# A change to a kernel

A Trainium2 kernel in Tile. Each change is traced through the code before it is run; then its result is given, and at the end why.

## The inputs

From the reference program:

~~~python
D_MODEL = 1024
BATCH = 1
SEQ = 1024
DEPTH = 1
PLE_DIM = 256
MLA_HEADS = 8
QK_NOPE = 64
QK_ROPE = 32
V_HEAD = 64
Q_LORA = 384
KV_LORA = 256
ROPE_THETA = 10000.0
Q_BLOCK = 128
SSM_WIDTH = 512
SSM_GROUP = 16
SSM_GROUPS = SSM_WIDTH // SSM_GROUP
SSM_STATE = 64
DT_MIN = 1e-3
DT_MAX = 1e-1
D_FF = 2816
LN_EPS = 1e-5
RMS_EPS = 1e-6
ALPHA = (2.0 * DEPTH) ** 0.25
BETA = (8.0 * DEPTH) ** -0.25
MLA_WIDTH = MLA_HEADS * V_HEAD
SPLIT_POINTS = (Q_LORA,
                Q_LORA + KV_LORA,
                Q_LORA + KV_LORA + QK_ROPE,
                Q_LORA + KV_LORA + QK_ROPE + SSM_WIDTH,
                Q_LORA + KV_LORA + QK_ROPE + SSM_WIDTH + D_MODEL)
IN_COLS = Q_LORA + KV_LORA + QK_ROPE + SSM_WIDTH + 2 * D_MODEL
kernel_name = "hybrid_mla_s5_macaron_deepnorm_encoder"
_first_inputs = setup_inputs
_narrow_inputs = setup_inputs
~~~

The reference program's inputs, by name, type and shape:

~~~text
x: float32 [1, 1024, 1024]
p: float32 [1, 1, 1024, 256]
ffn1_w1: float32 [1, 1024, 2816]
ffn1_w3: float32 [1, 1024, 2816]
ffn1_w2: float32 [1, 2816, 1024]
ln1_g: float32 [1, 1024]
ln1_b: float32 [1, 1024]
w_in: float32 [1, 1024, 3232]
q_norm_g: float32 [1, 384]
kv_norm_g: float32 [1, 256]
w_uq: float32 [1, 384, 8, 96]
w_uk: float32 [1, 256, 8, 64]
w_uv: float32 [1, 256, 8, 64]
w_o_attn: float32 [1, 512, 1024]
ssm_lam_re_f: float32 [1, 32, 64]
ssm_lam_im_f: float32 [1, 32, 64]
ssm_log_dt_f: float32 [1, 32]
ssm_b_re_f: float32 [1, 32, 64, 16]
ssm_b_im_f: float32 [1, 32, 64, 16]
ssm_c_re_f: float32 [1, 32, 16, 64]
ssm_c_im_f: float32 [1, 32, 16, 64]
ssm_lam_re_b: float32 [1, 32, 64]
ssm_lam_im_b: float32 [1, 32, 64]
ssm_log_dt_b: float32 [1, 32]
ssm_b_re_b: float32 [1, 32, 64, 16]
ssm_b_im_b: float32 [1, 32, 64, 16]
ssm_c_re_b: float32 [1, 32, 16, 64]
ssm_c_im_b: float32 [1, 32, 16, 64]
ssm_d: float32 [1, 32, 16]
w_glu: float32 [1, 512, 512]
w_o_ssm: float32 [1, 512, 1024]
w_out: float32 [1, 1024, 1024]
ln2_g: float32 [1, 1024]
ln2_b: float32 [1, 1024]
ffn2_w1: float32 [1, 1024, 2816]
ffn2_w3: float32 [1, 1024, 2816]
ffn2_w2: float32 [1, 2816, 1024]
ln3_g: float32 [1, 1024]
ln3_b: float32 [1, 1024]
ple_w_proj: float32 [1, 256, 1024]
ple_w_gate: float32 [1, 1024, 1024]
ln4_g: float32 [1, 1024]
ln4_b: float32 [1, 1024]
~~~

## The kernel

This version passes the check below. Parts that the changes do not touch are left out, as marked.

~~~python
from contextlib import ExitStack
from itertools import chain
import concourse.bass as bass
from concourse import mybir
from concourse.masks import make_identity
from concourse._compat import with_exitstack
F32 = mybir.dt.float32
F32R = mybir.dt.float32r
BF16 = mybir.dt.bfloat16
I32 = mybir.dt.int32
AF = mybir.ActivationFunctionType
ALU = mybir.AluOpType
AX = mybir.AxisListType
PSUM = bass.MemoryType.PSUM
DRAM = bass.MemoryType.DRAM
ALPHA = 2.0 ** 0.25
LN_EPS = 1e-5
RMS_EPS = 1e-6
D = 1024
NF = 22
HEADS = 8
SCALE = 96.0 ** -0.5
CH = 3
HB = 3
RAW = 4
NP = NF // 2
DUOS = [(p, min(2, NP - p)) for p in range(0, NP, 2)]
@with_exitstack
def layer_kernel(ctx, tc, A):
    nc = tc.nc
    enter = ctx.enter_context
    V, S, G, PE = nc.vector, nc.scalar, nc.gpsimd, nc.tensor
    cst = enter(tc.tile_pool(name="cst", bufs=1))
    wts = enter(tc.tile_pool(name="wts", bufs=3))
    xts = enter(tc.tile_pool(name="xts", bufs=4))
    sml = enter(tc.tile_pool(name="sml", bufs=4))
    dram = enter(tc.tile_pool(name="dram", bufs=1, space=DRAM))
    pup = enter(tc.tile_pool(name="pup", bufs=2, space=PSUM))
    pdn = enter(tc.tile_pool(name="pdn", bufs=4, space=PSUM))
    idt = cst.tile([128, 128], F32, name="idt")
    make_identity(nc, idt)
    def split(src, hi, lo):
        a = S.activation(hi, src, AF.Copy)
        return a, V.tensor_tensor(out=lo, in0=src, in1=hi.bitcast(F32), op=ALU.subtract)
    def load_raw(src, n=1024, note=None):
        raw = wts.tile([128, n], F32, tag="raw", bufs=RAW, name="raw")
        dma = nc.sync.dma_start(raw, src)
        if note is not None:
            note.append(dma)
        return raw
    def wload(src, tag="u", pool=None, bufs=None, n=1024):
        pool = pool or wts
        raw = load_raw(src, n)
        hi = pool.tile([128, n], F32R, tag=tag if tag == "v" else tag + "h", bufs=bufs, name="whi")
        lo = pool.tile([128, n], F32R, tag=tag if tag == "v" else tag + "l", bufs=bufs, name="wlo")
        split(raw, hi, lo)
        return hi, lo
    def mm3(out, pairs):
        n, last = 0, 3 * len(pairs) - 1
        for (ah, al), (bh, bl) in pairs:
            for a, b in ((ah, bh), (ah, bl), (al, bh)):
                PE.matmul(out, lhsT=a, rhs=b, start=(n == 0), stop=(n == last))
                n += 1
    def xtiles():
        hi = [xts.tile([128, 8, 512], F32R, tag="x", name="xhi") for _ in range(2)]
        lo = [xts.tile([128, 8, 512], F32R, tag="x", name="xlo") for _ in range(2)]
        return hi, lo
    def up(ps, w, xT, h):
        wh, wl = w
        mm3(ps, [((wh[:, k * 128:k * 128 + 128], wl[:, k * 128:k * 128 + 128]),
                  (xT[0][h][:, k, :], xT[1][h][:, k, :])) for k in range(8)])
    def up_pair(ps, ws, xT, h):
        for k in range(8):
            ks = slice(k * 128, k * 128 + 128)
            for p, (wh, wl) in zip(ps, ws):
                for i, (a, b) in enumerate(((wh, xT[0]), (wh, xT[1]), (wl, xT[0]))):
                    PE.matmul(p, lhsT=a[:, ks], rhs=b[h][:, k, :],
                              start=(k == 0 and i == 0), stop=(k == 7 and i == 2))
    def ln_params(t, g, b):
        for i, src in enumerate((g, b)):
            nc.sync.dma_start(t[:, i, :], src.to_broadcast([128, D]))
        return t[:, 0, :], t[:, 1, :]
    def layer_norm(a, sums, gt, bt, pool, out=None):
        nm, sq, v, y, rs = [sml.tile([128, 1], F32, tag=f"ln{i}", name=f"ln{i}") for i in range(5)]
        V.tensor_scalar(out=nm, in0=sums[:, 0:1], scalar1=sums[:, 1:2], scalar2=-1.0 / D,
                        op0=ALU.add, op1=ALU.mult)
        scratch = pool.tile([128, 1024], BF16, tag="s", bufs=2, name="scr")
        S.activation(scratch, a, AF.Square, bias=nm, accum_out=sq)
        V.tensor_scalar(out=v, in0=sq, scalar1=1.0 / D, scalar2=LN_EPS, op0=ALU.mult, op1=ALU.add)
        S.activation(sq, v, AF.Sqrt)
        V.reciprocal(y, sq)
        V.tensor_tensor(out=sq, in0=y, in1=y, op=ALU.mult)
        V.tensor_tensor(out=sq, in0=sq, in1=v, op=ALU.mult)
        V.tensor_scalar(out=sq, in0=sq, scalar1=-0.5, scalar2=1.5, op0=ALU.mult, op1=ALU.add)
        V.tensor_tensor(out=rs, in0=y, in1=sq, op=ALU.mult)
        cs = [slice(0, 1024)] if out is None else [slice(c, c + 512) for c in (0, 512)]
        for c in cs:
            V.scalar_tensor_tensor(out=a[:, c], in0=a[:, c], scalar=nm, in1=gt[:, c], op0=ALU.add, op1=ALU.mult)
        for c in cs:
            V.scalar_tensor_tensor(out=a[:, c], in0=a[:, c], scalar=rs, in1=bt[:, c], op0=ALU.mult, op1=ALU.add)
            if out is not None:
                nc.sync.dma_start(out[:, c], a[:, c])
    def transpose_in(a, j, xT, late):
        hi, lo = xT
        h, c = divmod(j, 4)
        cs = slice(c * 128, c * 128 + 128)
        n = 4 if late else 8
        for k0 in range(0, 8, n):
            t = (pdn if late else pup).tile([128, n * 128], F32, tag="dn" if late else "up", name="tln")
            for k in range(n):
                PE.transpose(t[:, k * 128:k * 128 + 128], a[:, (k0 + k) * 128:(k0 + k) * 128 + 128], idt)
            split(t.rearrange("p (k n) -> p k n", k=n), hi[h][:, k0:k0 + n, cs], lo[h][:, k0:k0 + n, cs])
    def blocks_of(xa, tb, tc_, td):
        a, b = slice(0, 4), slice(4, 8)
        return {1: [t[:, a, :] for t in xa], 2: [t[:, b, :] for t in xa],
                6: [t[:, a, :] for t in tb], 5: [t[:, b, :] for t in tb],
                7: [t[:, a, :] for t in tc_], 3: [t[:, b, :] for t in tc_],
                4: [td[:, a, :], td[:, b, :]]}
    def turned(srcs):
        t = pup.tile([128, 512 * len(srcs)], F32, tag="up", name="tln")
        for i, src in enumerate(srcs):
            for k in range(4):
                PE.transpose(t[:, i * 512 + k * 128:i * 512 + k * 128 + 128], src[:, k * 128:k * 128 + 128], idt)
        return t.rearrange("p (k n) -> p k n", n=128)
    def transpose_blocks(a, j, X):
        (xa, _, tc_, td), c = X, j % 4
        cs = slice(c * 128, c * 128 + 128)
        t = turned((a[j][:, 0:512], a[j][:, 512:1024]))
        if j < 4:
            split(t, xa[0][:, :, cs], xa[1][:, :, cs])
            return
        split(t[:, 0:4, :], td[:, 0:4, cs], td[:, 4:8, cs])
        split(t[:, 4:8, :], tc_[0][:, 4:8, cs], tc_[1][:, 4:8, cs])
    def differences(b11, b21, b12, b22):
        V.tensor_tensor(out=b22, in0=b22, in1=b12, op=ALU.subtract)
        V.tensor_tensor(out=b12, in0=b12, in1=b11, op=ALU.subtract)
        V.tensor_tensor(out=b11, in0=b22, in1=b11, op=ALU.add)
        V.tensor_tensor(out=b21, in0=b21, in1=b11, op=ALU.subtract)
    behind_splits = []
    def norm_in(steps, acc, gt, bt, xT, pool, done=None, lag=3, blocks=False):
        ready = []
        def bring(late):
            j = ready.pop(0)
            if blocks:
                transpose_blocks(acc, j, xT)
            else:
                transpose_in(acc[j], j, xT, late)
            if done:
                done(j)
        def finish(n=8):
            while ready and n:
                bring(True)
                n -= 1
        for j, sums in steps:
            with ExitStack() as after:
                for i in behind_splits:
                    after.enter_context(tc.issue_after(i.ins))
                layer_norm(acc[j], sums, gt, bt, pool)
            ready.append(j)
            if len(ready) > lag and ready[0] < 4:
                bring(False)
        return finish
    def down(acc, hs, ws, first, last):
        for j in range(8):
            sums = sml.tile([128, 2], F32, tag="sums", bufs=8, name="sums")
            for n in range(2):
                js, ns = slice(j * 128, j * 128 + 128), slice(n * 512, n * 512 + 512)
                p = pdn.tile([128, 512], F32, tag="dn", name="pd")
                mm3(p, [((h[0][:, js], h[1][:, js]), (w[0][:, ns], w[1][:, ns]))
                        for h, w in zip(hs, ws)])
                a = acc[j][:, ns]
                if first or last:
                    V.scalar_tensor_tensor(out=a, in0=a, scalar=ALPHA if first else 1.0, in1=p,
                                           op0=ALU.mult, op1=ALU.add,
                                           accum_out=sums[:, n:n + 1] if last else None)
                else:
                    V.tensor_tensor(out=a, in0=a, in1=p, op=ALU.add)
            yield j, sums
    def prod(out, a, b, first):
        n = 0
        for k in range(4):
            ks = slice(k * 128, k * 128 + 128)
            for x, y in ((a[0], b[0]), (a[0], b[1]), (a[1], b[0])):
                PE.matmul(out, lhsT=x[:, ks], rhs=y[:, k, :], start=(first and n == 0), stop=(n == 11),
                          skip_group_check=True)
                n += 1
    def slabs_in(src, p):
        return load_raw(src[p]), load_raw(src[p + NP])
    def sums_of(fp, r1, r2, hl=None):
        l, r = slice(0, 512), slice(512, 1024)
        if hl is None:
            hl = [wts.tile([128, 1024], F32R, tag=t, name=n) for t, n in (("uh", "whi"), ("ul", "wlo"))]
            split(r1, *hl)
        c = fp.tile([128, 1024], F32, tag="v", bufs=4, name="c")
        V.tensor_tensor(out=c[:, r], in0=r2[:, l], in1=r2[:, r], op=ALU.add)
        V.tensor_tensor(out=c[:, l], in0=c[:, r], in1=r1[:, l], op=ALU.subtract)
        sh, sl = [wts.tile([128, 1024], F32R, tag=t, name=n) for t, n in (("uh", "shi"), ("ul", "slo"))]
        split(c, sh, sl)
        V.tensor_tensor(out=r2[:, l], in0=r1[:, l], in1=r2[:, l], op=ALU.subtract)
        th, tl = [fp.tile([128, 1024], F32R, tag="v", bufs=4, name=n) for n in ("thi", "tlo")]
        split(r2, th, tl)
        V.tensor_tensor(out=r1[:, l], in0=r1[:, r], in1=c[:, l], op=ALU.subtract)
        f = fp.tile([128, 1024], F32R, tag="v", bufs=4, name="fhl")
# ... lines 204 to 207 left out
    def plain(B, ws, half, row, s):
        u, g = [pdn.tile([128, 512], F32, tag="dn", name=n) for n in ("pu", "pg")]
# ... lines 210 to 219 left out
        V.scalar_tensor_tensor(out=s, in0=s, scalar=0.5, in1=g, op0=ALU.mult, op1=ALU.mult)
    def ffn_up(fp, X, w1, w3, hd, first):
        l, r = slice(0, 512), slice(512, 1024)
        def big(name):
            return fp.tile([128, 1024], F32, tag="a", bufs=8, name=name)
        def product(A, B, left, right, d21, begun):
            x, z = begun
            y = pup.tile([128, 512], F32, tag="up", name="py")
# ... lines 228 to 239 left out
        def banks():
            return [pdn.tile([128, 512], F32, tag="dn", name=n) for n in ("px", "pz")]
        def start(A, B):
            x, z = banks()
            prod(x, A[1], B[1], True)
            prod(z, A[2], B[2], True)
            return x, z
        def finish(p, s1, s2):
            c1, c2 = big("c1"), big("c2")
            V.tensor_tensor(out=c1[:, l], in0=s1[:, r], in1=s2[:, r], op=ALU.add)
            V.tensor_tensor(out=c1[:, r], in0=c1[:, l], in1=s1[:, l], op=ALU.subtract)
            V.tensor_tensor(out=c2[:, l], in0=s1[:, l], in1=s1[:, r], op=ALU.subtract)
            V.tensor_tensor(out=c2[:, r], in0=s2[:, l], in1=c1[:, r], op=ALU.subtract)
            for i, t in ((1, s1[:, l]), (2, s2[:, l]), (4, s2[:, r]), (5, c1[:, l]), (6, c1[:, r]),
                         (7, c2[:, l]), (3, c2[:, r])):
                nc.sync.dma_start(hd[i - 1][p // 2][:, p % 2, :], t)
        s0, ends = first()
        for p in range(1, NP):
# ... lines 258 to 268 left out
            def times(x):
                V.scalar_tensor_tensor(out=s2[:, l], in0=s2[:, l], scalar=0.5, in1=x, op0=ALU.mult, op1=ALU.mult)
            product(A3, X, e1, e2, times, start(A3, X))
            V.scalar_tensor_tensor(out=s1, in0=s1, scalar=0.5, in1=e1, op0=ALU.mult, op1=ALU.mult)
            V.scalar_tensor_tensor(out=s2[:, r], in0=s2[:, r], scalar=0.5, in1=e2[:, r],
                                   op0=ALU.mult, op1=ALU.mult)
            finish(p, s1, s2)
    def ffn_down(fp, acc, x0, hd, w2, homes, hs):
        W, ends = {}, {}
        sums = [sml.tile([128, 2], F32, tag="sums", bufs=8, name="sums") for _ in range(8)]
        def block(i, q):
            p, n = DUOS[q]
            t, o = (W[i], p) if p < 8 else (ends[i[0]], 3 * i[1] + p - 8)
            return t[:, o:o + n, :]
        def fetch(i):
            if i[0] not in ends:
                ends[i[0]] = homes["end", i[0]]("w2e", F32)
            W[i] = homes[i]("w2w", F32)
            for q in range(len(DUOS)):
                p, n = DUOS[q]
                behind(lambda: nc.sync.dma_start(block(i, q), w2[i[0], i[1]][:, p:p + n, :]))
        def behind(load):
            if hs:
                with tc.issue_after(hs[-1].ins):
                    load()
            else:
                load()
        X = [pdn.tile([128, 512], F32, tag="dn", name="pd") for _ in range(4)]
        follows = {1: 5, 5: 6, 6: 3, 3: 7, 7: 2, 2: 4}
        ahead = None
        def hload(i, q):
            n = DUOS[q][1] * 512
            return load_raw(hd[i - 1][q].rearrange("p a b -> p (a b)")[:, 0:n], n, hs)
        def add(out, j, n, ps, first, last):
            a = acc[j][:, n * 512:n * 512 + 512]
            if first or last:
                V.scalar_tensor_tensor(out=a, in0=a, scalar=ALPHA if first else 1.0, in1=ps, op0=ALU.mult, op1=ALU.add,
                                       accum_out=sums[j][:, n:n + 1] if last else None)
            else:
                V.tensor_tensor(out=a, in0=a, in1=ps, op=ALU.add)
        b11, b12, b21, b22 = (0, 0), (0, 1), (1, 0), (1, 1)
        stages = ((1, 0, True, [(0, 0, True, False)]), (5, 1, True, [(4, 1, True, False)]),
                  (6, 0, False, [(0, 1, True, False)]), (3, 1, False, [(0, 1, False, True)]),
                  (7, 0, False, [(4, 1, False, True)]), (2, 1, True, [(0, 0, False, True)]),
                  (4, 0, False, [(4, 0, True, True)]))
        want = {1: b11, 5: b12, 6: b22, 2: b21}
        right = {1: b11, 5: b11, 6: b11, 3: b22, 7: b12, 2: b21, 4: b11}
        less = {5: (b12, b11), 6: (b22, b11), 7: (b22, b12), 4: (b21, b11)}
        for i, bank, fresh, reads in stages:
            if i == 1:
                fetch(want[i])
            if bank == 1 and fresh:
                yy = [pup.tile([128, 1024], F32, tag="up", name="pdy") for _ in range(2)]
                Y = [t[:, c:c + 512] for t in yy for c in (0, 512)]
            P = Y if bank else X
            held = []
            for q, (p, n) in enumerate(DUOS):
                if q == 0:
                    h = ahead or hload(i, 0)
                else:
                    h = hload(i, q)
                if q == len(DUOS) - 1 and i != 4:
                    ahead = hload(follows[i], 0)
                if q == 2 and i != 4 and follows[i] in want:
                    fetch(want[follows[i]])
                if q == 4 and i in (1, 5):
                    for j in range(4):
                        behind(lambda: nc.sync.dma_start(acc[j + (i == 5) * 4], x0[j + (i == 5) * 4]))
                w = block(right[i], q)
                if i in less:
                    x, y = (block(b, q) for b in less[i])
                    V.tensor_tensor(out=w, in0=x, in1=y, op=ALU.subtract)
                hh, hl = [wts.tile([128, 1024], F32R, tag=t, name=o) for t, o in (("uh", "hh"), ("ul", "hl"))]
                wh, wl = [fp.tile([128, 1024], F32R, tag="v", bufs=4, name=o) for o in ("wh", "wl")]
                split(h[:, 0:n * 512], hh[:, 0:n * 512], hl[:, 0:n * 512])
                last = split(w, *[t[:, 0:n * 512].rearrange("p (a b) -> p a b", a=n) for t in (wh, wl)])
                held.append((p, n, hh, hl, wh, wl))
                if i == 4 and 0 < q < 5:
                    behind_splits[:] = last
                    yield q - 1, sums[q - 1]
                    behind_splits.clear()
                if i == 4 and q == 4:
                    continue
                def part(t, first_p=held[0][0]):
                    for p, n, hh, hl, wh, wl in held:
                        for a in range(n):
                            ts = slice(a * 512 + t * 128, a * 512 + t * 128 + 128)
                            ws = slice(a * 512, a * 512 + 512)
                            for m, (x, y) in enumerate(((hh, wh), (hh, wl), (hl, wh))):
                                PE.matmul(P[t], lhsT=x[:, ts], rhs=y[:, ws], start=(fresh and p + a == 0 and m == 0),
                                          stop=(p + a == NP - 1 and m == 2), skip_group_check=True)
                for t in range(4):
                    part(t)
                    if q == len(DUOS) - 1:
                        for j, nn, first, last in reads:
                            add(None, j + t, nn, P[t], first, last)
                        if i == 4:
                            yield 4 + t, sums[4 + t]
                held = []
    def tok(t):
        return t.rearrange("(p j) d -> j p d", j=8)
    gad = dram.tile([8, 128, 1024], F32, name="gad")
    gbd = dram.tile([8, 128, 1024], F32, name="gbd")
    mbd = dram.tile([8, 128, 1024], F32, name="mbd")
    latd = dram.tile([6, 128, 1024], F32, name="latd")
    rmsd = dram.tile([2, 1, 1024], F32, name="rmsd")
    ud = dram.tile([4, 128, 1024], F32, name="ud")
    zd = dram.tile([4, 128, 1024], F32, name="zd")
    def half(state, h):
        for w, p in zip(*state):
            up(p[:, h * 512:h * 512 + 512], w, x1T, h)
    def begin(jobs):
        state = ([wload(A[src][m]) for src, m, _, _ in jobs],
                 [pup.tile([128, 1024], F32, tag="up", name="pg") for _ in jobs])
        half(state, 0)
        return state
    def project(ev, jobs, state=None):
        state = state or begin(jobs)
        half(state, 1)
        for (_, m, func, dst), p in zip(jobs, state[1]):
            o = ev.tile([128, 1024], F32, tag="ev", bufs=2, name="og")
            S.activation(o, p, func)
            nc.sync.dma_start(dst[m], o)
        return o
    gates = ([("w_gb", m, AF.Sigmoid, gbd) for m in range(8)]
             + [("w_ga", m, AF.Sigmoid, gad) for m in range(8)])
    x1d = dram.tile([8, 128, 1024], F32, name="x1d")
    def xx(name, dt=F32R, shape=(128, 8, 512)):
        return xts.tile(list(shape), dt, tag="x", name=name)
    hd = dram.tile([7, 6, 128, 2, 512], F32, name="hd")
    with tc.tile_pool(name="f1", bufs=1, reuse_waits="tile") as fp:
        def fx(name, dt=F32R, shape=(128, 8, 512)):
            return fp.tile(list(shape), dt, tag="x", bufs=3, name=name)
# ... lines 402 to 404 left out
        def first1():
            ws = []
            for name in ("ffn1_w1", "ffn1_w3"):
                raw = load_raw_tile()
                hl = [wts.tile([128, 1024], F32R, tag=t, name=n) for t, n in (("uh", "whi"), ("ul", "wlo"))]
                ws.append((raw, hl, A[name][0]))
            def part(c):
                for raw, (hi, lo), src in ws:
                    nc.sync.dma_start(raw[:, c], src[:, c])
                    split(raw[:, c], hi[:, c], lo[:, c])
            raws = [[None] * 4, [None] * 4]
            def bring(h, kp):
                raw = raws[h][kp] = fp.tile([128, 2, 512], F32, tag="a", bufs=8, name="rawx")
                for i in range(2):
                    nc.sync.dma_start(raw[:, i], A["xT"][h, :, 2 * kp + i, :])
                return raw
# ... lines 421 to 430 left out
            for kp in range(4):
                bring(1, kp)
            more.append([fp.tile([128, 1024], F32R, tag="v", bufs=4, name=n) for n in ("whi", "wlo")])
            split(r2, *more[1])
# ... lines 435 to 450 left out
            for row, s in ((1, s2), (0, s1)):
                last.append(plain(X1, w, 1, row, s[:, r]))
                next(last[-1]), next(last[-1])
            for _ in last[0]:
# ... lines 455 to 457 left out
            def ends():
                for _ in last[1]:
                    pass
                for kp in range(2):
                    split(raws[0][kp + 2], td[:, 2 * kp:2 * kp + 2], td[:, 2 * kp + 4:2 * kp + 6])
            return (s1, s2), ends
        def load_raw_tile():
            return wts.tile([128, 1024], F32, tag="raw", bufs=RAW, name="raw")
        ffn_up(fp, X1, A["ffn1_w1"], A["ffn1_w3"], hd, first1)
        acc = [fp.tile([128, 1024], F32, tag="a", bufs=8, name="acc") for _ in range(8)]
        homes = {(0, 0): fx, ("end", 0): fx, (0, 1): xx, (1, 1): xx, ("end", 1): xx, (1, 0): xx}
        hs = []
        dn = ffn_down(fp, acc, tok(A["x"]), hd, A["ffn1_w2"], homes, hs)
        def spill(j):
            nc.sync.dma_start(x1d[j], acc[j])
        first = next(dn)
        with tc.issue_after(hs[-8].ins):
            ln = ln_params(fx("ln", F32, (128, 2, 1024)), A["ln1_g"], A["ln1_b"])
        x1T = xtiles()
        finish = norm_in(chain([first], dn), acc, *ln, x1T, fp, spill, 2)
        us = [wload(A["w_u"][m]) if m < 3 else wload(A["w_u"][m], "v", fp, 4) for m in range(4)]
        for h in range(2):
            if h == 0:
                ps = [t[:, c:c + 512] for t in [pup.tile([128, 1024], F32, tag="up", name="pu") for _ in range(2)]
                      for c in (0, 512)]
            else:
                ps = [pdn.tile([128, 512], F32, tag="dn", name="pu") for _ in range(4)]
            for c in (0, 256) if h == 0 else (None,):
                for w, p in zip(us, ps):
                    if c is None:
                        up(p, w, x1T, h)
                    else:
                        mm3(p[:, c:c + 256], [(tuple(t[:, k * 128:k * 128 + 128] for t in w),
                                               tuple(t[0][:, k, c:c + 256] for t in x1T)) for k in range(8)])
            if h == 0:
                finish()
            for m, p in enumerate(ps):
                o = fp.tile([128, 512], F32, tag="s", bufs=2, name="ou")
                S.activation(o, p, AF.Copy)
                nc.sync.dma_start(ud[m][:, h * 512:h * 512 + 512], o)
    def latents(ev, tp):
        ones = tp.tile([128, 1], F32, name="ones")
        V.memset(ones, 1.0)
        def t(i, shape=(128, 512)):
            return tp.tile(list(shape), F32, tag=("WTr", "WTi", "M")[i], bufs=2, name="r")
        def squares(i, m0, n):
            tot = [t(0), t(0)]
            for m in range(m0, m0 + n):
                o = project(ev, [("w_lat", m, AF.Copy, latd)])
                for h in range(2):
                    sq = tot[h] if m == m0 else t(1)
                    S.activation(sq, o[:, h * 512:h * 512 + 512], AF.Square)
                    if m > m0:
                        last = V.tensor_tensor(out=tot[h], in0=tot[h], in1=sq, op=ALU.add)
            return tot, last
        def roots(i, n, tot):
            p = pdn.tile([128, 512], F32, tag="dn", name="pms")
            for j in range(8):
                PE.matmul(p[:, j:j + 1], lhsT=tot[j // 4][:, j % 4 * 128:j % 4 * 128 + 128], rhs=ones,
                          start=True, stop=True)
            v, s, y = [sml.tile([128, 8], F32, tag=f"rms{k}", bufs=2, name="rms") for k in range(3)]
            V.tensor_scalar(out=v, in0=p[:, 0:8], scalar1=1.0 / (128 * n), scalar2=RMS_EPS,
                            op0=ALU.mult, op1=ALU.add)
            S.activation(s, v, AF.Sqrt)
            V.reciprocal(y, s)
            V.tensor_tensor(out=s, in0=y, in1=y, op=ALU.mult)
            V.tensor_tensor(out=s, in0=s, in1=v, op=ALU.mult)
            V.tensor_scalar(out=s, in0=s, scalar1=-0.5, scalar2=1.5, op0=ALU.mult, op1=ALU.add)
            V.tensor_tensor(out=y, in0=y, in1=s, op=ALU.mult)
            nc.sync.dma_start(rmsd[i].rearrange("a (j p) -> p (a j)", j=8), y)
        q, _ = squares(0, 0, 3)
        kv, last = squares(1, 3, 2)
        roots(0, 3, q)
        project(ev, [("w_lat", 5, AF.Copy, latd)])
        roots(1, 2, kv)
        return last
    def attention(ap, ssm_out, second):
        Ps, qs, vts, pts, wq = {}, {}, {}, {}, []
        ap.tile([128, 1024], F32, tag="P", bufs=3, name="P0")
        tab = ap.tile([128, 1024], F32, name="tab")
        kt = [[ap.tile([128, 1024], F32R, name=f"k{e}{i}") for i in range(2)] for e in range(2)]
# ... lines 539 to 549 left out
        def values(hd):
            w = wload(A["w_uv"][hd // 4], n=512)
            vt = bp.tile([128, 8, 512], F32R, tag="vt", bufs=1, name="vt")
            for j in range(8):
                p = pdn.tile([128, 512], F32, tag="dn", name="pv")
                js = slice(j * 128, j * 128 + 128)
                mm3(p[:, 0:256], [((ckv[k][0][:, js], ckv[k][1][:, js]),
                                   tuple(t[:, k * 256:k * 256 + 256] for t in w)) for k in range(2)])
                v4 = vt[:, j, :].rearrange("p (a b c) -> p a b c", a=2, b=4)
                split(p[:, 0:256].rearrange("p (a b c) -> p a b c", a=2, b=2),
                      v4[:, :, 0:4:3, :], v4[:, :, 1:3, :])
            vts[hd // 4] = vt
        def keys(pr):
            w = wload(A["w_uk"][pr], n=256)
            for h in range(2):
                sl = slice(h * 512, h * 512 + 512)
                p = pdn.tile([128, 512], F32, tag="dn", name="pk")
                mm3(p, [(tuple(t[:, k * 128:k * 128 + 128] for t in w),
                         (ckv[k][0][:, sl], ckv[k][1][:, sl])) for k in range(2)])
                for R, d in ((even, kt[0]), (odd, kt[1])):
                    r = R["nope"]
                    split(p[r], d[0][r, sl], d[1][r, sl])
        def queries(hd, h):
            e = hd % 2
            R = (even, odd)[e]
            if h == 0:
                wq[:] = wload(A["w_uq"][hd], n=384)
                qs[hd] = [ap.tile([128, 1024], F32R, tag=t, bufs=2, name=t) for t in ("qh", "ql")]
# ... lines 578 to 582 left out
            p = pdn.tile([128, 512], F32, tag="dn", name="pq")
            mm3(p, [(tuple(t[:, k * 128:k * 128 + 128] for t in wq),
                     (cq[k][0][:, sl], cq[k][1][:, sl])) for k in range(3)])
            t = ap.tile([128, 512], F32, tag="qt", bufs=2, name="qt")
# ... lines 587 to 593 left out
        def weights(i):
# ... lines 595 to 599 left out
            p = pup.tile([128, 1024], F32, tag="up", name="ps")
# ... lines 601 to 603 left out
            mx = sml.tile([128, 1], F32, tag="mx", name="mx")
            sm = sml.tile([128, 1], F32, tag="sm", name="sm")
            V.reduce_max(mx, p, axis=AX.X)
            V.tensor_scalar(out=mx, in0=mx, scalar1=-SCALE, scalar2=None, op0=ALU.mult)
            P = ap.tile([128, 1024], F32, tag="P", bufs=3, name="P")
# ... lines 609 to 612 left out
        def turn(i):
            P = Ps.pop(i)
            if i % 2 == 0:
                where = [("pt0", "pt1"), ("ps0", "ps1")][i % 4 // 2], ("pt0", "pt1")
                pts[i // 2] = [[bp.tile([128, 4, 256], F32R, tag=tag, name="pt", bufs=2 if tag[1] == "t" else 1)
                                for tag in tags] for tags in where]
            cs = slice((i % 2) * 128, (i % 2) * 128 + 128)
            for q in range(2):
                tp = pdn.tile([128, 512], F32, tag="dn", name="tpp")
# ... lines 622 to 626 left out
        def mix(i):
# ... lines 628 to 630 left out
            p = pdn.tile([128, 512], F32, tag="dn", name="pov")
# ... lines 632 to 636 left out
            o = ap.tile([128, 256], F32, tag="o", bufs=2, name="o")
# ... lines 638 to 640 left out
            cs = slice(n * 256, n * 256 + 256)
            S.activation(Oh[r, pr, cs], o[r], AF.Copy)
            G.tensor_tensor(out=Ol[r, pr, cs], in0=o[r], in1=Oh[r, pr, cs].bitcast(F32), op=ALU.subtract)
        def ahead(i):
            hd, n = divmod(i, 8)
            if i < 64:
                if i and i % 16 == 0:
                    keys(hd // 2)
                weights(i)
                for h in range(2):
                    b = i + 7 - 3 * h
                    if b % 8 == 0 and 0 < b < 64:
                        queries(b // 8, h)
        keys(0)
# ... lines 655 to 664 left out
        Oh, Ol = [xts.tile([128, 4, 1024], F32R, tag="x", name="mx") for _ in range(2)]
# ... lines 666 to 677 left out
    def slab4(w, i):
        return [tuple(t[:, (i * 4 + k) * 128:(i * 4 + k) * 128 + 128] for t in w) for k in range(4)]
    aside, left = ExitStack(), ExitStack()
    pool = lambda stack, name, **kw: stack.enter_context(
        tc.tile_pool(name=name, bufs=1, reuse_waits="tile", **kw))
    sp = pool(left, "s5")
    s5p = pool(left, "s5p")
    step = s5_branch(tc, A, ud, zd, sp, s5p, dram, pdn, idt)
    next(step)
    step.send(latents(sp, s5p))
    for t in range(8):
        if t:
            next(step)
        for _ in range(1 if t in (0, 7) else 2):
            project(sp, [gates.pop(0)])
    job = [gates.pop(0)]
    begun = begin(job)
    last = next(step)
    with tc.issue_after(last.ins):
        project(sp, job, begun)
        project(sp, gates)
    zh, zl = [xts.tile([128, 4, 1024], F32R, tag="x", name="zs") for _ in range(2)]
    for m in range(4):
        for h in range(2):
            cs = slice(h * 512, h * 512 + 512)
            t = s5p.tile([128, 512], F32, tag=("c_re", "c_im", "bb_re", "bb_im", "T1r", "T1i", "Wr", "Wi")[2 * m + h],
                         name="zi")
            nc.sync.dma_start(t, zd[m][:, cs])
            split(t, zh[:, m, cs], zl[:, m, cs])
    left.close()
    ckp, shs = pool(aside, "ckp", side="right"), ExitStack()
    shp = pool(shs, "shp", side="right")
    sh, sl_ = [shp.tile([128, 4, 1024], F32R, name=n) for n in ("sh", "sl")]
    with tc.tile_pool(name="s5z", bufs=1, reuse_waits="tile") as zp:
        gq = zp.tile([128, 5], F32, name="gq")
# ... lines 713 to 715 left out
        for m in range(4):
            z = zp.tile([128, 1024], F32, tag="zT", bufs=4, name="zT")
            nc.sync.dma_start(z, zd[m])
            zT.append(z)
        lat, rstd = {}, {}
        for i, ms in ((1, (3, 4)), (0, (0, 1, 2))):
            r = zp.tile([128, 1024], F32, tag="rms", bufs=2, name="rms")
            nc.sync.dma_start(r, rmsd[i].to_broadcast([128, 1024]))
            for m in ms:
                lat[m] = zp.tile([128, 1024], F32, tag="lat", bufs=5, name="lat")
                nc.sync.dma_start(lat[m], latd[m])
                rstd[m] = r
        for m in range(4):
            w = wg[m // 2]
            p = pup.tile([128, 1024], F32, tag="up", name="pglu")
            for h in range(2):
                cs = slice(h * 512, h * 512 + 512)
                mm3(p[:, cs], [(wk, (zh[:, k, cs], zl[:, k, cs])) for k, wk in enumerate(slab4(w, m % 2))])
                s = zp.tile([128, 512], F32, tag="sg", bufs=2, name="sg")
# ... lines 735 to 737 left out
        ca, cb = [xts.tile([128, 4, 1024], F32R, tag="x", name="mx") for _ in range(2)]
        ckl = ckp.tile([128, 2, 1024], F32R, name="ckl")
# ... lines 740 to 746 left out
    gt = []
    def ssm_out(ms):
        for mm in ms:
            w = wload(A["w_o_ssm"][mm])
            for m in (2 * mm, 2 * mm + 1):
                if m % 4 == 0:
                    gt[:] = [xts.tile([128, 4, 1024], F32, tag="x", name="gb")]
# ... lines 754 to 756 left out
                p = pup.tile([128, 1024], F32, tag="up", name="pyb")
# ... lines 758 to 763 left out
    def second():
        shs.close()
        return pool(aside, "mlb", side="right")
# ... lines 767 to 769 left out
    x2d = dram.tile([8, 128, 1024], F32, name="x2d")
    fa = enter(tc.tile_pool(name="fa", bufs=1, reuse_waits="tile"))
    with tc.tile_pool(name="f2", bufs=1, reuse_waits="tile") as fp:
        acc = [fa.tile([128, 1024], F32, tag="a", bufs=8, name="acc") for _ in range(8)]
        for j in range(8):
            nc.sync.dma_start(acc[j], x1d[j])
        gt, bt = ln_params(fp.tile([128, 2, 1024], F32, name="ln"), A["ln2_g"], A["ln2_b"])
        mg = []
        def merge(m, w, hs, ws):
            ws.append(wload(A["w_out"][m], "d", fp, CH))
            if m % 4 == 0:
                mg[:] = [xts.tile([128, 4, 1024], F32, tag="x", name="mg") for _ in range(2)]
# ... lines 782 to 785 left out
            hh = fp.tile([128, 1024], F32R, tag="hh", bufs=HB, name="mh")
            hl = fp.tile([128, 1024], F32R, tag="hl", bufs=HB, name="ml")
            hs.append((hh, hl))
            p = pup.tile([128, 1024], F32, tag="up", name="pya")
            for h in range(2):
                sl = slice(h * 512, h * 512 + 512)
                mm3(p[:, sl], [(wk, (Oh[:, k, sl], Ol[:, k, sl])) for k, wk in enumerate(slab4(w, m % 2))])
                t = fp.tile([128, 512], F32, tag="s", bufs=2, name="mt")
# ... lines 794 to 809 left out
        steps = mix()
        first = next(steps)
        xa, tb = [[xx(n + e) for e in "hl"] for n in ("xa", "tb")]
        X2 = [xa, tb, None, None]
        def store(j):
            nc.sync.dma_start(x2d[j], acc[j])
        finish = norm_in(chain([first], steps), acc, gt, bt, X2, fp, store, 3, True)
    fb = enter(tc.tile_pool(name="fb", bufs=1, reuse_waits="tile"))
    class Both:
        def tile(self, *args, **kw):
            return (fa if kw.get("tag") == "a" else fb).tile(*args, **kw)
    def x16(name, dt=F32R, shape=(128, 8, 512)):
        return fb.tile(list(shape), dt, tag="x", bufs=3, name=name)
    fp = Both()
    X2[2:] = [[x16("tch"), x16("tcl")], x16("td")]
    X2b = blocks_of(*X2)
    def first2():
        l, r = slice(0, 512), slice(512, 1024)
        w = [[None, None], [None, None]]
        for row, i, name in ((0, 0, "ffn2_w1"), (0, 1, "ffn2_w3"), (1, 0, "ffn2_w1"), (1, 1, "ffn2_w3")):
            if row and i:
                hl = [fp.tile([128, 1024], F32R, tag="v", bufs=4, name=n) for n in ("whi", "wlo")]
# ... lines 832 to 835 left out
        s1, s2 = [wts.tile([128, 1024], F32, tag="raw", bufs=RAW, name="raw") for _ in range(2)]
# ... lines 837 to 842 left out
        c, last = 0, []
# ... lines 844 to 859 left out
        def ends():
            for _ in last[1]:
                pass
            td = X2[3]
            for c in (0, 2):
                t = turned((acc[c][:, r], acc[c + 1][:, r]))
                for i in range(2):
                    split(t[:, 4 * i:4 * i + 4], td[:, 0:4, cs[c + i]], td[:, 4:8, cs[c + i]])
        return (s1, s2), ends
    ffn_up(fp, X2b, A["ffn2_w1"], A["ffn2_w3"], hd, first2)
    acc = [fa.tile([128, 1024], F32, tag="a", bufs=8, name="acc") for _ in range(8)]
    hs = []
    dn = ffn_down(fp, acc, x2d, hd, A["ffn2_w2"], {(0, 0): xx, ("end", 0): xx, (0, 1): xx, (1, 1): xx,
                                               ("end", 1): x16, (1, 0): x16}, hs)
    first = next(dn)
    with tc.issue_after(hs[-8].ins):
        gt, bt = ln_params(x16("ln", F32, (128, 2, 1024)), A["ln3_g"], A["ln3_b"])
    x3T = [[f(n) for _ in range(2)] for f, n in ((xx, "xhi"), (x16, "xlo"))]
    finish = norm_in(chain([first], dn), acc, gt, bt, x3T, fp, lag=2)
    gt, bt = ln_params(x16("ln", F32, (128, 2, 1024)), A["ln4_g"], A["ln4_b"])
# ... lines 880 to 886 left out
    for n in range(2):
        ns = slice(n * 512, n * 512 + 512)
        def extra(i, src):
            if n == 0:
                hl = [fp.tile([128, 1024], F32R, tag="v", bufs=4, name=m) for m in ("whi", "wlo")]
            else:
                hl = [wq[:, 2 * i + e, :] for e in range(2)]
            split(load_raw(src), *hl)
            return hl
        wg = [extra(0, A["ple_w_gate"][n, i]) if i > 2 else wload(A["ple_w_gate"][n, i]) for i in range(4)]
        wp = extra(1, A["ple_w_proj"][n])
        for j in range(8):
# ... lines 899 to 902 left out
            p = pdn.tile([128, 512], F32, tag="dn", name="pgate")
# ... lines 904 to 906 left out
            q = pdn.tile([128, 512], F32, tag="dn", name="pproj")
            mm3(q, [((pT[k][0][:, js], pT[k][1][:, js]),
                     tuple(w[:, k * 512:k * 512 + 512] for w in wp)) for k in range(2)])
            s = fp.tile([128, 512], F32, tag="s", bufs=2, name="gs")
            S.activation(s, p, AF.Sigmoid)
            V.tensor_tensor(out=s, in0=s, in1=q, op=ALU.mult)
            if n == 0:
                sums4.append(sml.tile([128, 2], F32, tag="sums", bufs=8, name="sums4"))
# ... lines 915 to 923 left out
MAGIC = 12582912.0
def s5_branch(tc, A, ud, zd, keep, pool, dram, pdn, idt):
    nc = tc.nc
    V, S, G, PE = nc.vector, nc.scalar, nc.gpsimd, nc.tensor
    MUL, ADD, SUB = ALU.mult, ALU.add, ALU.subtract
    def tile(shape, tag, bufs=1, dt=F32):
        return pool.tile([128] + shape, dt, tag=tag, bufs=bufs, name=tag)
    def load(name, shape):
        t = tile(shape, name)
        nc.sync.dma_start(t, A[name])
        return t
    slots, room = {}, []
    def t32(name):
        if name not in slots:
            if not room:
                t = tile([16, 32], ("t2", "t3", "Xr")[len(slots) // 16])
                room.extend(t[:, i, :] for i in range(16))
            slots[name] = room.pop()
        return slots[name]
    def tt(out, a, b, op, eng=G):
        eng.tensor_tensor(out=out, in0=a, in1=b, op=op)
    def ts(out, a, s1, op0, s2=None, op1=None, eng=G):
        if op1 is None:
            eng.tensor_scalar(out=out, in0=a, scalar1=s1, scalar2=None, op0=op0)
        else:
            eng.tensor_scalar(out=out, in0=a, scalar1=s1, scalar2=s2, op0=op0, op1=op1)
    def stt(out, a, s, b, op0, op1, eng=G):
        if eng is V:
            V.scalar_tensor_tensor(out=out, in0=a, scalar=s, in1=b, op0=op0, op1=op1)
            return
        w = pool.tile([128, 32], F32, tag="w", bufs=2, name="w")
        G.tensor_scalar(out=w, in0=a, scalar1=s, scalar2=None, op0=op0)
        G.tensor_tensor(out=out, in0=w, in1=b, op=op1)
    def horner(out, x, coef, eng=G):
        ts(out, x, coef[-1], MUL, eng=eng)
        for c in coef[-2::-1]:
            stt(out, out, c, x, ADD, MUL, eng)
    def exp(out, x):
        q, r, p, z = t32("eq"), t32("er"), t32("ep"), t32("ez")
        ei = pool.tile([128, 32], I32, tag="ei", bufs=1, name="ei")
# ... lines 964 to 975 left out
    def floor_half(out, x):
        ts(out, x, 0.5, MUL, -0.25, ADD)
        ts(out, out, MAGIC, ADD)
        ts(out, out, MAGIC, SUB)
# ... lines 980 to 1006 left out
    def cmul(outr, outi, a, b, tmp, eng=G):
        tt(outr, a[0], b[0], MUL, eng)
        tt(tmp, a[1], b[1], MUL, eng)
        tt(outr, outr, tmp, SUB, eng)
        tt(outi, a[0], b[1], MUL, eng)
        tt(tmp, a[1], b[0], MUL, eng)
        tt(outi, outi, tmp, ADD, eng)
    cr, ci = load("c_re", [32, 16]), load("c_im", [32, 16])
    br, bi = tile([32, 16], "bb_re"), tile([32, 16], "bb_im")
    PV = [tile([32, 8], f"PV{i}") for i in range(2)]
    PW = [tile([32, 8], f"PW{i}") for i in range(2)]
# ... lines 1018 to 1048 left out
    def bc(t, n):
        return t[:, :, None].to_broadcast([128, 32, n])
    bigs = {V: tile([32, 16], "v1"), G: tile([32, 16], "v2")}
    def tmp(n, eng=G):
        return bigs[eng][:, :, 0:n]
# ... lines 1054 to 1074 left out
    def normed(a, b):
        tt(x3, a, a, MUL)
        tt(x4, b, b, MUL)
        tt(x3, x3, x4, ADD)
        ts(x3, x3, -0.5, MUL, 1.5, ADD)
        tt(a, a, x3, MUL)
        tt(b, b, x3, MUL)
# ... lines 1082 to 1101 left out
    kd = dram.tile([8, 64, 240], F32, name="kd")
    def gen(t):
        ss = slice(4 * t, 4 * t + 4)
        B4 = [128, 4, 8, 16]
        def x(a):
            return a[:, ss, :, None].to_broadcast(B4)
        def y(a):
            return a[:, ss, None, :].to_broadcast(B4)
# ... lines 1110 to 1119 left out
        WT = []
        for w, tag in ((Wr, "WTr"), (Wi, "WTi")):
            ps = pdn.tile([128, 512], F32, tag="dn", name="pw")
# ... lines 1123 to 1132 left out
        pk = pdn.tile([128, 512], F32, tag="dn", name="pkx")
# ... lines 1134 to 1137 left out
        K = tile([240], "K")
# ... lines 1139 to 1142 left out
        V.scalar_tensor_tensor(out=K[0:64, c], in0=eye[0:64, :], scalar=dsk[0:64, t:t + 1], in1=K[0:64, c],
                               op0=MUL, op1=ADD)
        nc.sync.dma_start(kd[t], K[0:64, :])
        M = tile([4, 128], "M", 2)
# ... lines 1147 to 1149 left out
        C_, S_ = tile([4, 8, 16], "Cw"), tile([4, 8, 16], "Sw")
        with tc.issue_after(tie.ins) if t == 0 else ExitStack():
            cmul(C_, S_, (x(T2[0]), x(T2[1])), (y(T1[0]), y(T1[1])), g2, V)
        CS = [o.rearrange("p s a b -> p s (a b)") for o in (C_, S_)]
        return Vf, WT, M, CS
    def scan(t, ops):
        Vf, WT, M, (C_, S_) = ops
        E = []
        for i in range(2):
            e = pdn.tile([128, 512], F32, tag="dn", name="pe")
# ... lines 1160 to 1176 left out
        X = x1, x3 = tile([4, 128], "Xr"), tile([4, 128], "Xi")
# ... lines 1178 to 1190 left out
    def read_out(t, ops, X):
        Vf, _, M, _ = ops
        yp = pdn.tile([128, 512], F32, tag="dn", name="py")
# ... lines 1194 to 1204 left out
    U = keep.tile([128, 32, 128], F32, name="U")
# ... lines 1206 to 1212 left out
    for t in range(8):
        X = scan(t, ops)
        nxt = gen(t + 1) if t < 7 else None
        yield
        last = read_out(t, ops, X)
        ops = nxt
    yield last
def pack(inputs):
# ... lines 1221 to 1223 left out
    def slab(w):
        k, m = w.shape
        return w.reshape(k // 128, 128, m // 128, 128).transpose(2, 1, 0, 3).reshape(m // 128, 128, k)
    def slab2(w):
        t = slab(w)
        m, _, k = t.shape
        return t.reshape(m // 2, 2, 128, k).transpose(0, 2, 1, 3).reshape(m // 2, 128, 2 * k)
    def rows2(w):
        k, n = w.shape
        return w.reshape(k // 256, 2, 128, n).transpose(0, 2, 1, 3).reshape(k // 256, 128, 2 * n)
# ... lines 1234 to 1267 left out
    def lanes(name):
        return np.stack([a[f"ssm_{name}_f"][0], a[f"ssm_{name}_b"][0]])
# ... lines 1270 to 1278 left out
    out["eye16"] = np.tile(np.eye(16, dtype=np.float32), (8, 1))
# ... lines 1280 to 1287 left out
def kernel(**inputs):
# ... lines 1289 to 1293 left out
    for name, a in pack(inputs).items():
        arrays[f"in_{name}_dram"] = a
        aps[name] = nc.dram_tensor(f"in_{name}_dram", a.shape, mybir.dt.from_np(a.dtype),
                                   kind="ExternalInput").ap()
    aps["out"] = nc.dram_tensor("out_0_dram", (1024, 1024), F32, kind="ExternalOutput").ap()
# ... lines 1299 to 1303 left out
~~~

## The check

Each version is built for the chip and then run in the instruction-level simulator with its race detector on. The run must end, and the outputs must be finite and agree with the reference within bounds. A version can fail by a data race, a semaphore race, a deadlock, NaN or inf, wrong values, a read of memory that it has not written, or a refusal by the build. The simulator fills memory that was never written with NaN and refuses most reads of bytes that still belong to an earlier tile. Tile gives a tile its slot at its first write; tiles of one tag take their slots in the order in which the code first writes them, while other ready work may be reordered; a deadlock over slots is found when the kernel is built. The race detector takes semaphore waits and drains, with what follows from them, as order. Queue order serves between TensorE's matmuls and transposes, except in the row-tile case below; on another engine it does not order a compute instruction's write after an earlier compute instruction's read, whatever the distance. It also counts as data races, when nothing orders them, two engines on one PSUM bank and 32-partition quadrant, reads included; two matmuls from different row tiles of one tiling mode into one bank and quadrant; and two Pool instructions in which different Q7 cores both read or both write the same 16 partitions, the cores being counted from each operand's start partition. A wait on an engine's compute instruction covers its earlier compute instructions. Most reads of SBUF or PSUM bytes last written under another tensor's name are refused, padding included.

## Change 1, to the kernel above

~~~diff
--- before.py
+++ after.py
@@ -137,8 +137,8 @@
         V.tensor_tensor(out=b11, in0=b22, in1=b11, op=ALU.add)
         V.tensor_tensor(out=b21, in0=b21, in1=b11, op=ALU.subtract)
     behind_splits = []
-    def norm_in(steps, acc, gt, bt, xT, pool, done=None, lag=3, blocks=False):
-        ready = []
+    def norm_in(steps, acc, gt, bt, xT, pool, done=None, lag=3, blocks=False, hold=False):
+        ready, left = [], []
         def bring(late):
             j = ready.pop(0)
             if blocks:
@@ -147,11 +147,18 @@
                 transpose_in(acc[j], j, xT, late)
             if done:
                 done(j)
-        def finish(n=8):
+        def finish(n=8, late=True):
+            while left and late:
+                j, sums = left.pop(0)
+                layer_norm(acc[j], sums, gt, bt, pool)
+                ready.append(j)
             while ready and n:
-                bring(True)
+                bring(late)
                 n -= 1
         for j, sums in steps:
+            if hold and j > 3:
+                left.append((j, sums))
+                continue
             with ExitStack() as after:
                 for i in behind_splits:
                     after.enter_context(tc.issue_after(i.ins))
@@ -313,7 +320,7 @@
                   (4, 0, False, [(4, 0, True, True)]))
         want = {1: b11, 5: b12, 6: b22, 2: b21}
         right = {1: b11, 5: b11, 6: b11, 3: b22, 7: b12, 2: b21, 4: b11}
-        less = {5: (b12, b11), 6: (b22, b11), 7: (b22, b12), 4: (b21, b11)}
+        less = {5: (b12, b11), 6: (b22, b11), 7: (b22, b12)}
         for i, bank, fresh, reads in stages:
             if i == 1:
                 fetch(want[i])
@@ -343,6 +350,8 @@
                 split(h[:, 0:n * 512], hh[:, 0:n * 512], hl[:, 0:n * 512])
                 last = split(w, *[t[:, 0:n * 512].rearrange("p (a b) -> p a b", a=n) for t in (wh, wl)])
                 held.append((p, n, hh, hl, wh, wl))
+                if i == 2:
+                    V.tensor_tensor(out=block(b11, q), in0=w, in1=block(b11, q), op=ALU.subtract)
                 if i == 4 and 0 < q < 5:
                     behind_splits[:] = last
                     yield q - 1, sums[q - 1]
@@ -474,7 +483,7 @@
         with tc.issue_after(hs[-8].ins):
             ln = ln_params(fx("ln", F32, (128, 2, 1024)), A["ln1_g"], A["ln1_b"])
         x1T = xtiles()
-        finish = norm_in(chain([first], dn), acc, *ln, x1T, fp, spill, 2)
+        finish = norm_in(chain([first], dn), acc, *ln, x1T, fp, spill, 2, hold=True)
         us = [wload(A["w_u"][m]) if m < 3 else wload(A["w_u"][m], "v", fp, 4) for m in range(4)]
         for h in range(2):
             if h == 0:
@@ -483,6 +492,8 @@
             else:
                 ps = [pdn.tile([128, 512], F32, tag="dn", name="pu") for _ in range(4)]
             for c in (0, 256) if h == 0 else (None,):
+                if c == 256:
+                    finish(late=False)
                 for w, p in zip(us, ps):
                     if c is None:
                         up(p, w, x1T, h)
@@ -524,13 +535,19 @@
             V.tensor_tensor(out=s, in0=s, in1=v, op=ALU.mult)
             V.tensor_scalar(out=s, in0=s, scalar1=-0.5, scalar2=1.5, op0=ALU.mult, op1=ALU.add)
             V.tensor_tensor(out=y, in0=y, in1=s, op=ALU.mult)
-            nc.sync.dma_start(rmsd[i].rearrange("a (j p) -> p (a j)", j=8), y)
+            def store():
+                q = pdn.tile([128, 512], F32, tag="dn", name="prs")
+                PE.transpose(q[0:8, 0:128], y, idt)
+                o = sp.tile([8, 128], F32, tag="ev", bufs=2, name="or")
+                S.activation(o, q[0:8, 0:128], AF.Copy)
+                nc.sync.dma_start(rmsd[i].rearrange("a (j p) -> (a j) p", j=8), o)
+            return store
         q, _ = squares(0, 0, 3)
         kv, last = squares(1, 3, 2)
-        roots(0, 3, q)
+        stores = [roots(0, 3, q)]
         project(ev, [("w_lat", 5, AF.Copy, latd)])
-        roots(1, 2, kv)
-        return last
+        stores.append(roots(1, 2, kv))
+        return last, stores
     def attention(ap, ssm_out, second):
         Ps, qs, vts, pts, wq = {}, {}, {}, {}, []
         ap.tile([128, 1024], F32, tag="P", bufs=3, name="P0")
@@ -684,12 +701,15 @@
     s5p = pool(left, "s5p")
     step = s5_branch(tc, A, ud, zd, sp, s5p, dram, pdn, idt)
     next(step)
-    step.send(latents(sp, s5p))
+    last, stores = latents(sp, s5p)
+    step.send(last)
     for t in range(8):
         if t:
             next(step)
         for _ in range(1 if t in (0, 7) else 2):
             project(sp, [gates.pop(0)])
+        while stores:
+            stores.pop(0)()
     job = [gates.pop(0)]
     begun = begin(job)
     last = next(step)
~~~

### Trace

1. The diff in order.
- `norm_in`: new argument `hold`, new list `left`; with `hold`, blocks j > 3 skip `layer_norm` and are stored in `left`.
- `finish(n, late=True)`: drains `left` only when `late`, then calls `bring(late)` in place of `bring(True)`.
- `ffn_down`: key 4 leaves `less`; in stage 2 a VectorE subtract writes `block(b11, q)`.
- FFN1's `norm_in` call: lag 2, `hold=True`.
- The w_u loop: `finish(late=False)` at c == 256, between the two column passes of h = 0. PSUM tags "up" (pup) and possibly "dn" are involved.
- `roots`: the transposing DMA becomes a closure `store` with a PE transpose into a "dn" bank, an ACT copy to an `[8, 128]` tile of tag "ev", and a DMA. `latents` returns `last, stores`.
- The S5 loop: `step.send(last)`, then the stores run after the projection of t = 0.

2. Does the moved subtract keep its value? Stage 4 formerly had `right[4]` = b11 with x = b21, y = b11, so b11 = b21 - b11. Stage 2 has `right[2]` = b21, so `w` is block b21, and the new line computes `in0=w, in1=block(b11, q)`, the same difference. Between stage 6 and stage 4 the only stages are 3 (b22), 7 (writes b12 from b22 and b12) and 2. Nobody else reads b11 there. At q = 4, for p = 8, n = 2, `block` takes `ends[0]` at offsets 0..1 and `ends[1]` likewise; q = 5 has p = 10, n = 1, also in `ends`. For q = 0, p = 0, n = 2, it takes `W`. Shapes `[128, n, 512]` agree. The operands are SBUF F32 on VectorE. The value is unchanged, and b21 is released sooner than before, since stage 4 no longer reads it.

3. What does `hold` leave behind? Run `for j, sums in steps` with lag 2. The yields come as 0, 1, 2, 3 (q - 1 for q = 1..4), then 4 + t for t = 0..3.
- j = 0: normed, ready [0].
- j = 1: ready [0, 1].
- j = 2: ready [0, 1, 2], length 3 > 2, `bring(False)` on 0, leaving [1, 2].
- j = 3: ready [1, 2, 3], `bring(False)` on 1, leaving [2, 3].
- j = 4..7: `left.append`, `continue`, so the bring test is never reached.
On return ready is [2, 3] and left is [4, 5, 6, 7]. In the old code j = 4 and j = 5 caused `bring(False)` on 2 and 3 inside `norm_in`, before the w_u loop began. That work now lies elsewhere.

4. Are columns of `x1T` read before they are written? At h = 0, c = 0, `t[0][:, k, c:c + 256]` covers columns 0..255, which are blocks 0 and 1, both brought. At c = 256 columns 256..511 belong to blocks 2 and 3, and `finish(late=False)` stands in front of them. `while left and late` is skipped; `while ready and n` brings 2 and then 3. Blocks 4..7 come with the later `finish()`, before h = 1. So no unwritten column is read in code order. What remains is where these transposes get their PSUM.

5. Which PSUM does `bring(False)` use here? `transpose_in(acc[j], j, xT, late)` with late False gives n = 8 and `(pdn if late else pup).tile([128, n * 128], F32, tag="dn" if late else "up", name="tln")`: a `[128, 1024]` F32 tile, 4096 bytes per partition, two banks, tag "up". The pool is `pup = ...(name="pup", bufs=2, space=PSUM)`, so tag "up" has two slots. Who holds them at that point?

6. For h = 0 the code takes `[pup.tile([128, 1024], F32, tag="up", name="pu") for _ in range(2)]`, cut into four 512-column pieces `ps`. The trip c = 0 runs `mm3(p[:, c:c + 256], ...)` for all four pairs:
- w0 writes columns 0..255 of pu0's left half, the first write of pu0, which takes a slot.
- w1 writes pu0's right half.
- w2 makes the first write of pu1, which takes the other slot.
- w3 writes pu1's right half.
Both slots are now owned by pu0 and pu1. Then c = 256: `finish(late=False)` calls `bring(False)` on j = 2, and tln's first transpose needs an "up" slot. It is the third tile in this tag's order of first writes after the two pu tiles.

7. When does a pu tile release? Its accessors include the c = 256 matmuls and the later `S.activation(o, p, AF.Copy)` in `for m, p in enumerate(ps)`. The activation follows those matmuls. The c = 256 matmuls read `x1T` columns 256..511, written by `split(t.rearrange(...), hi[h][:, k0:k0 + n, cs], ...)` from tln. So tln waits for pu0 to be released; pu0 waits for its activation; the activation waits for the c = 256 matmul; the matmul waits for the split of tln. That is a closed cycle.

8. Can reordering escape it? Tiles of one tag are first written in code order, so tln cannot overtake pu0 and pu1, whose first writes stand at c = 0. Blocks 0 and 1 brought inside `norm_in` had earlier "up" tiles, and those end with their splits; they do not widen two slots to three. Could the pool be larger? pup holds 2 slots of two banks and pdn 4 slots of one, which fill the 8 banks that the Trainium skill gives PSUM per partition. Would the dn pool be used? Only with `late` True, and this call passes False. Had the call kept `bring(True)`, the tile would have been a "dn" bank; the change passes `bring(late)`. The printed code leaves no exit.

9. The held sums, briefly: `sums` tiles of tag "sums", bufs 8, are eight in `ffn_down`, and no further tile of that tag is taken before the late `finish()`, so `left` keeps live tiles. `spill` for blocks 2..7 moves later and `x1d` is read much later in f2.

10. The `roots` stores: y is `[128, 8]`, its transpose `[8, 128]` goes into `q[0:8, 0:128]` with `idt` 128 × 128. ACT copies PSUM to an SBUF tile of tag "ev", whose slots are sized by the `[128, 1024]` tiles. y has tag rms2 with bufs 2, and two calls of `roots` make two y tiles, so both stay live. Row j, column p of the output goes to element j*128 + p of `rmsd[i]`, matching the old `a (j p) -> p (a j)` view. `sp` is a name of the enclosing function, set before `latents` is called. `step.send(last)` sends the same instruction as before. This part closes.

11. Weighing: the subtract and the stores hold. The `finish(late=False)` call asks for a third "up" tile while both pu tiles are mid-accumulation and themselves need what that tile carries. The cycle follows from code order and two slots, on every schedule. It is expected to surface as a slot deadlock while the kernel is built, before any simulated value exists.

Verdict before the run: it deadlocks (chance of passing: 3 in 100).

### Result

The version deadlocked.

~~~text
DeadlockException: Deadlock detected!
Tile raw_5596 (needed by I-5597, InstDMACopy from kernel.py::47) is waiting for a slot of tag 'raw' (without tag= or offset=, a tile's tag is its name) of pool 'wts' (bufs=4); all of that tag's slots are held by raw_5346, raw_5406, raw_5470, raw_5536.
Tile whi_5348 (needed by I-5350, InstActivation from kernel.py::43) is waiting for a slot of tag 'uh' of pool 'wts' (bufs=3); all of that tag's slots are held by whi_4553, whi_4559, whi_4565.
Tile tln_4673 (needed by I-4674, InstMatmult from kernel.py::111) is waiting for a slot of tag 'up' of pool 'pup' (bufs=2); all of that tag's slots are held by pu_4575, pu_4576.
If the tiles on a line above must be live at the same time, raise bufs= for their tag or give some of them another tag.
  line 1319, in kernel: with _tile.TileContext(nc, schedule_with_timeline_sim=True) as tc:
~~~

## Trying a fix

Steps 5 to 8 found it: tln_4673 waits for "up" while pu_4575 and pu_4576 hold both slots; the raw and whi lines queue behind. The line at fault is `bring(late)`: `late` should only keep `left` back, so the transposes need "dn" banks again.

~~~diff
--- before.py
+++ after.py
@@ -154,5 +154,5 @@
                 ready.append(j)
             while ready and n:
-                bring(late)
+                bring(True)
                 n -= 1
         for j, sums in steps:
~~~

Blocks 2 and 3 now take four one-bank "dn" tiles. The four pd tiles of X have had their last reads in stage 4, and h = 1 writes its own pu tiles only after the late `finish()`, so each tln ends with its split and waits on nothing behind it. The delayed norms still run before h = 1. The remaining risk is the `prs` bank among the S5 tiles, partly in left-out lines, which probably end before it. Chance of passing: 88 in 100.

The patched version passed the check.

The run confirms that the "up" request for blocks 2 and 3 was the fault and that no second one stood behind it; the patched version was not run on a chip. The patch cures it. It gives up only the two-bank tiles for these blocks: each now takes two "dn" tiles and two calls of `split`. Another place, not run here, would be a `finish(late=False)` before the c = 0 pass; that gives up having the c = 0 matmuls stand in front of the transposes of blocks 2 and 3.

## Why change 1 failed

The rule that decides is that a tile waits until a slot of its tag is released, and a slot is released only after the last use of the tile that holds it. The message shows the wait, and `bufs=2` in the code gives the count.

Before the change `norm_in` brought blocks 2 and 3 through `pup` before any pu tile was written, and `finish` used `bring(True)`.

On a chip. The build stops while the instructions are being ordered, so no program exists and nothing reaches a chip.

The trace in hindsight. Steps 5 to 8 decided it. Step 9 is false in "`spill` for blocks 2..7 moves later": in code order only the spill calls of blocks 2 and 3 move past matmuls. Blocks 4..7 were already brought, and spilled, in the `finish()` after the h = 0 matmuls, since `ready[0] < 4` kept them out of the bring inside `norm_in`; for these blocks it is the norms that move past the matmuls. Step 7 is too wide in giving columns 256..511 to one tln: block 2 writes 256..383 and block 3, through its own tile, the rest; the cycle needs only the first. Step 11's "mid-accumulation" is loose: each c pass is its own start-to-stop group, so the pu tiles are half filled, with no group open. The patched version keeps the b11 subtract of step 2, the held sums of step 9 and the `roots` stores of step 10, and passes the check with them.

To carry over. When a call that takes tiles is moved between the passes that fill other tiles, check which pool and tag its arguments select, and whether the holders of those slots can be released without what the call produces.
